# A change to a kernel

A Trainium2 kernel in raw Bass. Each change is traced through the code before it is run; then its result is given, and at the end why.

## The inputs

From the reference program:

~~~python
D_MODEL = 1024
BATCH = 1
SEQ = 512
DEPTH = 1
DEC_BATCH = 8
DEC_SEQ = 4
PAST_LEN = 2048
PAGE_SIZE = 128
DN_HEADS = 8
DN_HEAD_DIM = 128
DN_WIDTH = DN_HEADS * DN_HEAD_DIM
CONV_W = 4
DN_CONV_CH = 3 * DN_WIDTH
DN_CHUNK = 64
NSA_HEADS = 16
NSA_KV_HEADS = 2
NSA_GROUP = NSA_HEADS // NSA_KV_HEADS
NSA_HEAD_DIM = 64
NSA_WIDTH = NSA_HEADS * NSA_HEAD_DIM
NSA_KV_WIDTH = NSA_KV_HEADS * NSA_HEAD_DIM
CMP_BLOCK = 32
CMP_STRIDE = 16
CMP_RATIO = CMP_BLOCK // CMP_STRIDE
SLC_BLOCK = 64
N_SELECT = 16
WINDOW = 512
Q_BLOCK = 64
N_EXPERTS = 64
TOP_K = 6
N_GROUPS = 8
TOPK_GROUPS = 4
D_EXPERT = 256
D_SHARED = 256
ROUTED_SCALE = 2.5
MOE_BLOCK = 128
D_IN_PROJ = 4 * DN_WIDTH + 2 * DN_HEADS + NSA_WIDTH + 6 * NSA_KV_WIDTH + 3 * NSA_HEADS + 2 * D_MODEL
DEEPNORM_ALPHA = (2.0 * DEPTH) ** 0.25
DEEPNORM_BETA = (8.0 * DEPTH) ** -0.25
LN_EPS = 1e-5
RMS_EPS = 1e-6
NEG = -1e30
FORCE_BONUS = 1e6
F32 = jnp.float32
kernel_name = 'hybrid_gdn_nsa_moe_deepnorm_step'
~~~

The reference program's inputs, by name, type and shape:

~~~text
x_prompt: float32 [1, 512, 1024]
x_sample: float32 [8, 4, 1024]
cache_cmp_kv: float32 [1, 160, 128, 2, 2, 64]
cache_slc_kv: float32 [1, 160, 128, 2, 2, 64]
cache_win_kv: float32 [1, 8, 512, 2, 2, 64]
state_delta_S: float32 [1, 8, 8, 128, 128]
state_delta_conv: float32 [1, 8, 3, 3072]
page_table: int32 [8, 16]
w_in: float32 [1, 1024, 8000]
dn_conv_w: float32 [1, 4, 3072]
dn_A_log: float32 [1, 8]
dn_dt_bias: float32 [1, 8]
dn_norm_w: float32 [1, 128]
nsa_cmp_w1: float32 [1, 2, 2048, 64]
nsa_cmp_pos: float32 [1, 2, 32, 64]
nsa_cmp_w2: float32 [1, 2, 64, 64]
w_out: float32 [1, 1024, 1024]
ln1_g: float32 [1, 1024]
ln1_b: float32 [1, 1024]
w_router: float32 [1, 1024, 64]
b_router: float32 [1, 64]
w_exp_gate: float32 [1, 64, 1024, 256]
w_exp_up: float32 [1, 64, 1024, 256]
w_exp_down: float32 [1, 64, 256, 1024]
w_sh_gate: float32 [1, 1024, 256]
w_sh_up: float32 [1, 1024, 256]
w_sh_down: float32 [1, 256, 1024]
ln2_g: float32 [1, 1024]
ln2_b: float32 [1, 1024]
~~~

## The kernel

This version passes the check below. Parts that the changes do not touch are left out, as marked.

~~~python
from contextlib import ExitStack
import numpy as np
import concourse.bass as bass
from concourse import mybir
D = 1024
NP_TOK = 512
NB, NT = 8, 4
NS_TOK = NB * NT
NTOK = NP_TOK + NS_TOK
PAST, PAGE, NPOOL = 2048, 128, 160
NPG = PAST // PAGE
H, DH = 8, 128
CH = 3 * H * DH
QH, KVH, G, HD = 16, 2, 8, 64
WIN = 512
NE, DE = 64, 256
ALPHA = 2.0 ** 0.25
NEG = -1e30
P = 128
KD = D // P
NTILE = 5
# ... lines 22 to 27 left out
NCMP_P = 31
NCMP_S = 127
NBLK = 33
TOP_K = 6
ROUTED_SCALE = 2.5
ARENA = 38720
FIXED = 3
WIDE = [0, 1, 2] + [7 + 5 * n for n in range(1)]
FAR = 8192
RING = 6
GRING = 20
# ... lines 39 to 124 left out
def build(nc, io):
# ... lines 126 to 128 left out
    AX = mybir.AxisListType
    ctx = ExitStack()
    with ctx:
        def sb(name, shape, dt=fp32):
            return ctx.enter_context(nc.sbuf_tensor(name, shape, dt))
        def sem(name):
            taken.append(nc.alloc_semaphore(name=f"{name}_{stage[0]}"))
            return taken[-1]
# ... lines 137 to 154 left out
        hT = sb("hT", [P, KD, NTOK])
        kvt = sb("kvt", [P, NTILE, KVW])
        ident = sb("ident", [P, P])
# ... lines 158 to 166 left out
        arena = sb("arena", [P, ARENA])
        psum = ctx.enter_context(nc.psum_tensor("bank", [P, 8 * 512], fp32))
        banks = [psum[:, i * 512:(i + 1) * 512] for i in range(8)]
# ... lines 170 to 182 left out
        b.at = ARENA - RING * D
        wh = [b(KD, P) for _ in range(RING)]
        b.at = 0
# ... lines 186 to 196 left out
        rn = b(2, NTOK)
        gb = b(2, NTILE, P)
        kbT = b(NTOK)
        eg = b(NTOK)
        qgT = b(NTOK)
# ... lines 202 to 218 left out
        oT = b(NTOK)
        sgz = b(2, NTOK)
        cg = b(3, 27)
        assert b.at <= ARENA - RING * D, b.at
        q = Carve()
        qA = q(QH, NP_TOK)
        mgB = q(8, NTOK)
# ... lines 226 to 232 left out
        low = q.at
        q.at = low
# ... lines 235 to 244 left out
        assert q.at <= ARENA - RING * D
# ... lines 246 to 249 left out
        assert q.at <= tail
        q.at = tail
# ... lines 252 to 256 left out
        assert q.at <= ARENA, q.at
        q.at = low
# ... lines 259 to 269 left out
        at = q.at
        PTp.append(q(2, 5 * 512))
        assert q.at <= few, (q.at, few)
        q.at = at
        cmp_bias = q(4, QH, NCMP_P)
        sc_c = q(2, QH, 32)
        assert q.at <= at + 5 * 1024
        bf16 = mybir.dt.bfloat16
        flat = [v.rearrange("p k n -> p (k n)") for v in (xT, qA)]
        q.at = low
# ... lines 280 to 285 left out
        assert q.at <= few, (q.at, few)
        q.at = few
# ... lines 288 to 294 left out
        assert q.at <= tail, (q.at, tail)
        q.at = tail
# ... lines 297 to 299 left out
        assert q.at <= ARENA, q.at
        pages_at = lambda v: v.rearrange("p (g c) -> p g c", c=512)
        early = arena[:, 8192 + 8 * NTOK + NTILE * QH * 3:][:, 0:4 * 512]
# ... lines 303 to 311 left out
        spare.at = 0
        spare_flat = kvt.rearrange("p t c -> p (t c)")
        def sp_(*shape):
            n = width(shape)
            ap = spare_flat[:, spare.at:spare.at + n]
            spare.at += n
            assert spare.at <= 4 * KVW, spare.at
# ... lines 319 to 357 left out
        d.at = KD * NTOK
        x1 = d(NTILE, D)
        lnw = d(4, D)
# ... lines 361 to 363 left out
        slots, slots_half, room, far = lists[:, 0:P], lists[:, P:2 * P], lists[:, 2 * P:2 * P + NE], lists[:, 2 * P + NE:]
        bnst = d(2, 6)
        lnst = d(4)
        keep_d = d.at
        wout = [v[:, 0:KD // 2 * D].rearrange("p (k n) -> p k n", n=D) for v in flat]
        wr = d(KD, NE)
        brow = d(NE)
        tokens = d(NTILE, 3)
        before8 = d(G, G)
        routing = d(2 * NE + 2)
        rt = [d(NTILE, NE) for _ in range(6)]
# ... lines 375 to 380 stand in the diff
        shd = d(2, D)
        shs = [d(DE) for _ in range(3)]
        loads_end = d.at
        d.at = keep_d + 4000
        d.at = loads_end - 2048 - 3 * DE - 4096
# ... lines 386 to 390 left out
        key = d(NE)
        perm = d(NE)
        ranks = d(2)
# ... lines 394 to 415 stand in the diff
        y_rows = nc.dram_tensor("y_rows", (NTOK * TOP_K, D), fp32).ap()
        tk = {n: sb(n, [P, NTILE, H]) for n in ("beta", "gg", "gcum", "bg", "kd", "glast", "hbeta", "tmpa", "tmpb", "tmpc")}
        hb = sb("hb", [P, 2, H])
        page_ids = sb("page_ids", [1, NB * NPG], mybir.dt.int32)
        page_all = sb("page_all", [P, NB * NPG], mybir.dt.int32)
        pair_ids = sb("pair_ids", [P, NGRP], mybir.dt.int32)
# ... lines 422 to 430 left out
        def tok(t):
            return (t * P, P if t < 4 else NS_TOK)
# ... lines 433 to 440 left out
        xt_banked = sem("xt_banked")
# ... lines 442 to 502 left out
        h_ready = sem("h_ready")
# ... lines 504 to 508 left out
        def _(sp):
            for t, (name, dst) in enumerate((("ident", ident[:, :]), ("tri", tri[:, :]), ("tri_s", tri_s[:, :]),
# ... lines 511 to 515 left out
            w = io["w_in"][0].rearrange("(k p) n -> p k n", p=P)
# ... lines 517 to 540 left out
            blocks = [COL_QKV, COL_QKV + D, COL_QKV + 2 * D, COL_Z, COL_MG]
# ... lines 542 to 576 left out
        def _(pe):
            mm, tr = nc.tensor.matmul, nc.tensor.transpose
            pe.wait_ge(consts_in, 16 * 7)
            pe.wait_ge(x_in, 32)
            for t in range(NTILE):
                _, n = tok(t)
                for half in range(2):
# ... lines 584 to 586 left out
                    for k in range(4):
                        last = tr(banks[i % 2][:, k * P:k * P + n], xrow[0:n, t, (4 * half + k) * P:(4 * half + k + 1) * P],
                                  ident[0:n, 0:n])
                    last.then_inc(xt_banked, 1)
            pe.wait_ge(xt_ready, 2 * NTILE)
            pe.wait_ge(wkv_in, 32)
            for t in range(NTILE):
                t0, n = tok(t)
# ... lines 595 to 610 left out
            tr(banks[5][:, 0:96], y[0:96, 0, 0:P], ident[0:96, 0:96]).then_inc(cw_banked, 1)
# ... lines 612 to 637 left out
            def delta(h):
# ... lines 639 to 675 left out
                tr(b6[0:32, P:2 * P], act[:, 2, S0:], ident[:, :]).then_inc(tok_banked, 1)
# ... lines 677 to 692 left out
                tr(b6[0:32, 0:32], U[0:32, 4, 0:32], ident[0:32, 0:32]).then_inc(t_banked, 1)
# ... lines 694 to 761 left out
        def _(sc):
            actv = nc.scalar.activation
            step = Steps(sc, act_step)
            for t in range(NTILE):
                t0, n = tok(t)
                for half in range(2):
                    i = 2 * t + half
                    sc.wait_ge(xt_banked, i + 1)
# ... lines 770 to 825 left out
            def delta(h):
# ... lines 827 to 834 left out
                if h >= 1:
                    sc.wait_ge(h_ready, h)
# ... lines 837 to 1185 left out
        def _(pe):
            mm, tr = nc.tensor.matmul, nc.tensor.transpose
# ... lines 1188 to 1401 left out
            def acc_turned(job):
                pe.wait_ge(od_saved, job + 1)
                bank = turn_bank()
                tr(bank[0:HD, 0:P], acc[:, SAMPLE_JOBS[job][0]], ident[:, :]).then_inc(tr_banked, 1)
            def kept_turned(job):
# ... lines 1407 to 1409 left out
                tr(bank[0:32, 0:P], kept[:, pair % 2, 0:32], ident[:, :]).then_inc(tr_banked, 1)
# ... lines 1411 to 1720 left out
        def _(pool):
# ... lines 1722 to 1727 left out
            for g in range(NGRP):
# ... lines 1729 to 1731 left out
                nc.gpsimd.indirect_dma_start(out=ring[:, g % GRING], out_offset=None, in_=pair_pool,
                                             in_offset=bass.IndirectOffsetOnAxis(ap=pair_ids[:, g:g + 1], axis=0),
                                             bounds_check=NPOOL * 64 - 1, oob_is_err=False).then_inc(page_in[g % GRING], 16)
            slc_pool = io["cache_slc_kv"][0].rearrange("n (j b) s h d -> (n j) (b s h d)", b=2)
            def page_pair(seq, g):
                nc.gpsimd.indirect_dma_start(out=seq_rows[seq][g], out_offset=None, in_=slc_pool,
                                             in_offset=bass.IndirectOffsetOnAxis(ap=pair_ids[:, seq * 8 + g:seq * 8 + g + 1], axis=0),
                                             bounds_check=NPOOL * 64 - 1, oob_is_err=False).then_inc(slc_in[seq], 16)
# ... lines 1740 to 1769 left out
        def _(dve):
# ... lines 1771 to 1826 left out
            wide = lambda v: v.rearrange("p (h o) -> p h o", o=1).to_broadcast([P, QH, NCMP_P])
            def cmp_max(t):
# ... lines 1829 to 1835 left out
                step(V.tensor_tensor(live, live, wide(cst[t % 2]), ALU.subtract), cs_max)
            def cmp_share(t):
                live, c = sc_c[:, t % 2, :, 0:NCMP_P], cst[t % 2]
                dve.wait_ge(cs_exp, t + 1)
                step(V.tensor_reduce(c, live, AX.X, ALU.add))
                step(V.reciprocal(c, c))
                step(V.scalar_tensor_tensor(c, c, cmp_any[:, t:t + 1], g4[:, t, :, 0], ALU.mult, ALU.mult))
                step(V.tensor_tensor(live, live, wide(c), ALU.mult), cs_ready)
# ... lines 1844 to 1892 left out
            def merge(p):
                dve.wait_ge(vals_banked, p + 1)
                step(V.tensor_tensor(mgB[:, p, 0:NP_TOK], banks[6], mgB[:, p, 0:NP_TOK], ALU.mult), acc_used)
                V.tensor_tensor(hT[:, p, 0:NP_TOK], hT[:, p, 0:NP_TOK], mgB[:, p, 0:NP_TOK], ALU.add)
# ... lines 1897 to 1932 left out
            def job_max(job):
# ... lines 1934 to 1952 left out
                V.tensor_reduce(neg_s[:, b:b + 1], low_s[:, b, 0:nc_ + 1], AX.X, ALU.min).then_inc(sd_max, 1)
# ... lines 1954 to 1985 left out
            step(V.tensor_reduce(gate, g3.rearrange("p a (h b) -> p a b h", b=3), AX.X, ALU.add))
# ... lines 1987 to 2002 left out
            step(V.tensor_tensor(hT[:, :, NP_TOK:], hT[:, :, NP_TOK:], mgB[:, :, NP_TOK:], ALU.add), of_ready)
# ... lines 2004 to 2010 left out
        sh_in = sem("sh_in")
        o_banked = sem("o_banked")
        res_ready = sem("res_ready")
# ... lines 2014 to 2019 stand in the diff
        lg_banked = sem("lg_banked")
        sc_exp = sem("sc_exp")
        lg_saved = sem("lg_saved")
        mask_ready = sem("mask_ready")
# ... lines 2024 to 2030 left out
        first_in = sem("first_in")
# ... lines 2032 to 2041 left out
        def _(sp):
            sp.dma_start(x1[:, 0:4, :], io["x_prompt"][0].rearrange("(t p) d -> p t d", p=P)).then_inc(d_in, 16)
            sp.dma_start(x1[0:NS_TOK, 4, :], io["x_sample"].rearrange("b t d -> (b t) d")).then_inc(d_in, 16)
            for n, name in enumerate(("ln1_g", "ln1_b", "ln2_g", "ln2_b")):
                sp.dma_start(lnw[:, n], io[name].to_broadcast([P, D])).then_inc(d_in, 16)
            sp.dma_start(wr, io["w_router"][0].rearrange("(k p) n -> p k n", p=P)).then_inc(r_in, 16)
            sp.dma_start(brow, io["b_router"].to_broadcast([P, NE])).then_inc(r_in, 16)
            sp.dma_start(before8, io["before8"].rearrange("p (a b) -> p a b", a=G)).then_inc(r_in, 16)
            sp.dma_start(tokens, io["tokens"].rearrange("p (t c) -> p t c", c=3)).then_inc(r_in, 16)
            sp.dma_start(routing, io["routing"]).then_inc(r_in, 16)
            sp.dma_start(lists, io["lists"]).then_inc(r_in, 16)
            sp.dma_start(shgu[:, :, 0:DE], io["w_sh_gate"][0].rearrange("(k p) n -> p k n", p=P)).then_inc(sh_in, 16)
            sp.dma_start(shgu[:, :, DE:], io["w_sh_up"][0].rearrange("(k p) n -> p k n", p=P)).then_inc(sh_in, 16)
# ... lines 2055 to 2068 stand in the diff
            sp.wait_ge(first_in, 16 * 9)
        @block.tensor
        def _(pe):
            mm, tr = nc.tensor.matmul, nc.tensor.transpose
            for t in range(NTILE):
                t0, n = tok(t)
                if t >= 2:
                    pe.wait_ge(res_ready, 2 * (t - 1))
                for half in range(2):
                    for k in range(KD):
                        last = mm(banks[2 * (t % 2) + half][0:n, :], hT[:, k, t0:t0 + n], wout[k // 4][:, k % 4, half * 512:half * 512 + 512],
                                  start=(k == 0), stop=(k == KD - 1))
                last.then_inc(o_banked, 1)
            for t in range(NTILE):
                t0, n = tok(t)
                pe.wait_ge(x1_ready, t + 1)
                for half in range(2):
# ... lines 2086 to 2088 left out
                    for k in range(4):
                        last = tr(banks[4 + i % 2][:, k * P:k * P + n], x1[0:n, t, (4 * half + k) * P:(4 * half + k + 1) * P], ident[0:n, 0:n])
# ... lines 2091 to 2093 left out
            for t in range(NTILE):
                t0, n = tok(t)
                for k in range(KD):
                    last = mm(banks[6][0:n, t * NE:(t + 1) * NE], xT[:, k, t0:t0 + n], wr[:, k], start=(k == 0), stop=(k == KD - 1))
            last.then_inc(lg_banked, 1)
            pe.wait_ge(sh_in, 48)
            for t in range(NTILE):
                t0, n = tok(t)
                if t >= 1:
                    pe.wait_ge(s_h_ready, t)
                for k in range(KD):
                    last = mm(banks[0][0:n, :], xT[:, k, t0:t0 + n], shgu[:, k], start=(k == 0), stop=(k == KD - 1))
                last.then_inc(s_gu_banked, 1)
                pe.wait_ge(s_h_ready, t + 1)
                for f in range(2):
                    last = tr(banks[1][:, f * P:f * P + n], shs[1][0:n, f * P:f * P + P], ident[0:n, 0:n])
# ... lines 2110 to 2126 left out
            for t in range(NTILE):
                last = tr(banks[4 + t // 4][:, t % 4 * P:t % 4 * P + P], maskg[:, t].rearrange("p a e -> p (a e)"), ident[:, :])
# ... lines 2129 to 2141 left out
                last = mm(banks[7][:, 320:384], ones[:, :], mask[:, u], start=(u == 0), stop=(u == 4))
            last.then_inc(pos_banked, 1)
        @block.scalar
# ... lines 2145 to 2155 stand in the diff
                    i = 2 * t + half
                    sc.wait_ge(x1t_banked, i + 1)
                    actv(xT[:, 4 * half:4 * half + 4, t0:t0 + n], banks[4 + i % 2][:, :].rearrange("p (k n) -> p k n", k=4)[:, :, 0:n],
# ... lines 2159 to 2161 left out
            for t in range(NTILE):
                n = tok(t)[1]
                sc.wait_ge(s_gu_banked, t + 1)
                actv(shs[0][0:n], banks[0][0:n, 0:DE], ACT.Silu).then_inc(s_sg_ready, 1)
# ... lines 2166 to 2172 left out
        def _(dve):
# ... lines 2174 to 2176 left out
            def norm(t, i, gain, done):
                n = tok(t)[1]
                for half in range(2):
                    step(V.bn_stats(bnst[0:n, half], x1[0:n, t, half * 512:half * 512 + 512]))
                step(V.bn_aggr(lnst[0:n, 0:2], bnst[0:n]), var_ready)
                dve.wait_ge(rstd_ready, i + 1)
                step(V.tensor_scalar(x1[0:n, t], x1[0:n, t], lnst[0:n, 0:1], lnst[0:n, 3:4], ALU.subtract, ALU.mult))
                step(V.tensor_tensor(x1[0:n, t], x1[0:n, t], lnw[0:n, gain], ALU.mult))
                step(V.tensor_tensor(x1[0:n, t], x1[0:n, t], lnw[0:n, gain + 1], ALU.add), done)
            for t in range(NTILE):
                n = tok(t)[1]
                dve.wait_ge(o_banked, t + 1)
                for half in range(2):
                    cs = slice(half * 512, half * 512 + 512)
                    step(V.scalar_tensor_tensor(x1[0:n, t, cs], x1[0:n, t, cs], ALPHA, banks[2 * (t % 2) + half][0:n, :], ALU.mult, ALU.add), res_ready)
                norm(t, t, 0, x1_ready)
            dve.wait_ge(lg_banked, 1)
            dve.wait_ge(r_in, 96)
            score, sel_, tmp, tmp2, pre, pre2 = rt
            mask = sel_
            step(V.memset(score[:, 4], 0.0))
            step(V.tensor_copy(score[:, 0:4], banks[6][:, 0:4 * NE].rearrange("p (t e) -> p t e", e=NE)))
            step(V.tensor_copy(score[0:NS_TOK, 4], banks[6][0:NS_TOK, 4 * NE:5 * NE]), lg_saved)
            dve.wait_ge(x1_out, 16 * NTILE)
            for t in range(NTILE):
                n = tok(t)[1]
                dve.wait_ge(s_gu_banked, t + 1)
                dve.wait_ge(s_sg_ready, t + 1)
                step(V.tensor_tensor(shs[1][0:n], shs[0][0:n], banks[0][0:n, DE:], ALU.mult), s_h_ready)
                dve.wait_ge(s_y_banked, t + 1)
                for half in range(2):
                    cs = slice(half * 512, half * 512 + 512)
                    step(V.scalar_tensor_tensor(x1[0:n, t, cs], x1[0:n, t, cs], ALPHA, banks[2 + half][0:n, :], ALU.mult, ALU.add), s_y_added)
# ... lines 2210 to 2213 left out
            for t in range(NTILE):
                for g in range(G):
# ... lines 2216 to 2218 left out
            wide = gs.rearrange("p t (o i) -> p t o i", o=1).to_broadcast([P, NTILE, G, G])
            tall = gs.rearrange("p t (j o) -> p t j o", o=1).to_broadcast([P, NTILE, G, G])
            step(V.tensor_tensor(gr[0], wide, tall, ALU.is_gt))
            step(V.tensor_tensor(gr[1], wide, tall, ALU.is_equal))
            step(V.tensor_tensor(gr[1], gr[1], before8.rearrange("p (o j) i -> p o j i", o=1).to_broadcast([P, NTILE, G, G]), ALU.mult))
            step(V.tensor_tensor(gr[0], gr[0], gr[1], ALU.add))
            step(V.tensor_reduce(gs, gr[0], AX.X, ALU.add))
            step(V.tensor_scalar(gs, gs, 3.5, NEG, ALU.is_gt, ALU.mult))
            eight = lambda v: v.rearrange("p t (g j) -> p (t g) j", j=8)
            step(V.tensor_tensor(eight(sel_), eight(sel_), gs.rearrange("p t (g o) -> p (t g) o", o=1).to_broadcast([P, NTILE * G, 8]), ALU.add))
# ... lines 2229 to 2232 left out
            step(V.tensor_reduce(cnt, tmp, AX.X, ALU.add))
# ... lines 2234 to 2246 left out
            step(V.tensor_reduce(cnt, G_, AX.X, ALU.add))
# ... lines 2248 to 2263 left out
            step(V.tensor_reduce(ranks[:, 1:2], key, AX.X, ALU.add))
# ... lines 2265 to 2286 left out
            step(V.tensor_reduce(cnt[0:1, 0:1], key[0:1], AX.X, ALU.max))
            step(V.tensor_scalar(over_i[0:1, 0:1], cnt[0:1, 0:1], 0.0, None, ALU.is_gt))
        block_ctx.close()
# ... lines 2290 to 2296 stand in the diff
        onehot_ready = sem("onehot_ready")
        list_banked = sem("list_banked")
        vals_ready = sem("vals_ready")
        list_ready = sem("list_ready")
        xt_banked = sem("xt_banked")
# ... lines 2302 to 2305 left out
        h_ready = sem("h_ready")
        ht_banked = sem("ht_banked")
        ht_saved = sem("ht_saved")
        y_banked = sem("y_banked")
        ys_a = sem("ys_a")
# ... lines 2311 to 2316 stand in the diff
        def _(sp):
            def refill(i, b):
                sp.wait_ge(gu_banked, i + 1)
# ... lines 2320 to 2328 stand in the diff
            refill(NE - 4, 0)
        @block.gpsimd
        def _(pool):
            x1_halves = x1_rows.rearrange("n (h d) -> (n h) d", h=2)
# ... lines 2333 to 2345 stand in the diff
                if wide:
# ... lines 2347 to 2365 stand in the diff
        @block.tensor
        def _(pe):
            mm, tr = nc.tensor.matmul, nc.tensor.transpose
            def make_list(i):
                pe.wait_ge(onehot_ready, i + 1)
                if i >= 1:
                    pe.wait_ge(vals_ready, i)
                for t in range(NTILE):
# ... lines 2374 to 2385 stand in the diff
                if i >= 3:
                    pe.wait_ge(we_in[b], 32 * (i // 3))
                pe.wait_ge(xt_saved_a, i + 1)
                if i >= 1:
                    pe.wait_ge(h_ready, i)
                if i in WIDE:
# ... lines 2392 to 2402 stand in the diff
                if i >= 1:
                    pe.wait_ge(ht_saved, i)
                for f in range(2):
                    if i in WIDE:
                        last = tr(banks[3][:, f * P:(f + 1) * P], hid[:, f * P:(f + 1) * P], ident[:, :])
                    else:
                        last = tr(banks[3][:, f * 64:(f + 1) * 64], hid[64:P, f * P:(f + 1) * P], ident[64:P, 64:P])
                last.then_inc(ht_banked, 1)
            def down(i):
                b = i % 3
                if i >= 3:
                    pe.wait_ge(wd_in[b], 16 * (i // 3))
# ... lines 2415 to 2418 left out
                for f in range(2):
                    for n in range(2):
                        cols = slice(n * 512, n * 512 + 512)
                        if i in WIDE:
                            last = mm(banks[4 + n], hidT[:, f], wde[b][:, f, cols], start=(f == 0), stop=(f == 1))
                        else:
# ... lines 2425 to 2432 stand in the diff
                if i >= 1:
                    down(i - 1)
# ... lines 2435 to 2442 stand in the diff
            actv = nc.scalar.activation
            def save_rows(i):
                sc.wait_ge(xt_banked, i + 1)
                actv(xgT[:, 0:4], banks[0].rearrange("p (k n) -> p k n", k=4), ACT.Copy).then_inc(xt_saved_a, 1)
            def save_out(i):
                sc.wait_ge(y_banked, i + 1)
                if i >= 2:
                    sc.wait_ge(y_out[i % 2], 16 * (i // 2))
                actv(ys[i % 2][:, 0:512], banks[4] if i in WIDE else banks[4 + i % 2], ACT.Copy).then_inc(ys_a, 1)
            save_rows(0)
            for i in range(NE):
                sc.wait_ge(gu_banked, i + 1)
                if i >= 1:
                    sc.wait_ge(h_ready, i)
                if i in WIDE:
                    actv(sg, banks[2][:, 0:DE], ACT.Silu).then_inc(sg_ready, 1)
                else:
                    actv(sg[64:P], banks[2][0:64, 0:DE], ACT.Silu).then_inc(sg_ready, 1)
# ... lines 2461 to 2469 left out
        def _(dve):
            V = nc.vector
            def match(i):
                if i >= 2:
                    dve.wait_ge(list_banked, i - 1)
                which = slots if i in WIDE else slots_half
                V.tensor_tensor(onehot[i % 2], which.rearrange("p (o s) -> p o s", o=1).to_broadcast([P, NTILE, P]),
# ... lines 2477 to 2490 stand in the diff
            def save_out(i):
                dve.wait_ge(y_banked, i + 1)
                if i >= 2:
# ... lines 2494 to 2520 stand in the diff
        xg_in = sem("xg_in")
        y_out = sem("y_out")
        pool_turns = sem("pool_turns")
# ... lines 2524 to 2528 left out
        vals_ready = sem("vals_ready")
        room_used = sem("room_used")
        list_ready = sem("list_ready")
        xt_banked = sem("xt_banked")
# ... lines 2533 to 2535 left out
        h_ready = sem("h_ready")
# ... lines 2537 to 2542 left out
        PASSES = (NTOK + P - 1) // P - 1
        def for_each_expert(eng, expert, before=None):
# ... lines 2545 to 2549 left out
                    with eng.Fori(0, NE) as e:
                        expert(e, r * NE + e + 1)
        @block.sync
# ... lines 2553 to 2561 stand in the diff
        @block.gpsimd
        def _(pool):
            def expert(e, n):
                pool.wait_ge(list_ready, n)
                pool.sem_inc(pool_turns, 1)
                nc.gpsimd.indirect_dma_start(out=xg[0], out_offset=None, in_=x1_rows,
                                             in_offset=bass.IndirectOffsetOnAxis(ap=rows_i[:, 0, 0:1], axis=0),
                                             bounds_check=NTOK - 1, oob_is_err=False).then_inc(xg_in, 16)
                pool.wait_ge(ys_ready, n)
                pool.sem_inc(pool_turns, 1)
                nc.gpsimd.indirect_dma_start(out=y_rows, out_offset=bass.IndirectOffsetOnAxis(ap=rows_i[:, 0, 1:2], axis=0),
                                             in_=ys[0], in_offset=None,
                                             bounds_check=NTOK * TOP_K - 1, oob_is_err=False).then_inc(y_out, 16)
                pool.wait_ge(y_out, n * 16)
# ... lines 2576 to 2578 left out
        def _(pe):
            mm, tr = nc.tensor.matmul, nc.tensor.transpose
            def expert(e, n):
                pe.wait_ge(onehot_ready, n)
                for t in range(NTILE):
                    last = mm(banks[7][:, 0:9], onehot[0][:, t], Rb[:, t, :, bass.ds(e, 1)].rearrange("p c o -> p (c o)"),
                              start=(t == 0), stop=(t == NTILE - 1))
                last.then_inc(list_banked, 1)
                pe.wait_ge(xg_in, n * 16)
                for k in range(KD):
                    last = tr(banks[k // 4][:, k % 4 * P:(k % 4 + 1) * P], xg[0][:, k * P:(k + 1) * P], ident[:, :])
                last.then_inc(xt_banked, 1)
# ... lines 2591 to 2597 stand in the diff
                    last = tr(banks[3][:, f * P:(f + 1) * P], hid[:, f * P:(f + 1) * P], ident[:, :])
                last.then_inc(ht_banked, 1)
                pe.wait_ge(ht_saved, n)
                for half in range(2):
                    for f in range(2):
                        last = mm(banks[4 + half][:, :], hidT[:, f], wde[0][:, f, half * 512:half * 512 + 512], start=(f == 0), stop=(f == 1))
# ... lines 2604 to 2606 left out
        def _(sc):
            actv = nc.scalar.activation
            def expert(e, n):
                sc.wait_ge(xt_banked, n)
                actv(xgT[:, 0:4], banks[0][:, :].rearrange("p (k n) -> p k n", k=4), ACT.Copy)
                actv(xgT[:, 4:8], banks[1][:, :].rearrange("p (k n) -> p k n", k=4), ACT.Copy).then_inc(xt_saved, 1)
                sc.wait_ge(gu_banked, n)
                actv(sg, banks[2][:, 0:DE], ACT.Silu).then_inc(sg_ready, 1)
# ... lines 2615 to 2618 left out
        def _(dve):
# ... lines 2620 to 2624 left out
            def expert(e, n):
                V.tensor_tensor(onehot[0], slots.rearrange("p (o s) -> p o s", o=1).to_broadcast([P, NTILE, P]),
                                pos[:, :, bass.ds(e, 1)].to_broadcast([P, NTILE, P]), ALU.is_equal).then_inc(onehot_ready, 1)
                dve.wait_ge(list_banked, n)
                V.tensor_reduce(vals[:, 0], banks[7][:, 0:9].rearrange("p (a c) -> p c a", a=3), AX.X, ALU.add).then_inc(vals_ready, 1)
                dve.wait_ge(vals_ready, n)
# ... lines 2631 to 2637 stand in the diff
                dve.wait_ge(y_out, n * 16)
                dve.sem_inc(dve_turns, 1)
            V.tensor_tensor(pos, pos, room.rearrange("p (o e) -> p o e", o=1).to_broadcast([P, NTILE, NE]), ALU.subtract).then_inc(room_used, 1)
# ... lines 2641 to 2657 left out
        def _(sp):
            def store(t):
                sp.wait_ge(out_ready, t + 1)
                dst = io["out0"][0, t * P:(t + 1) * P] if t < 4 else io["out1"].rearrange("b t d -> (b t) d")
                sp.dma_start(dst, x1[0:tok(t)[1], t]).then_inc(out_done, 16)
            for t in range(NTILE):
                t0, n = tok(t)
                if t >= 2:
                    store(t - 2)
                sp.dma_start(y6[t % 2][0:n], y_view[t0:t0 + n]).then_inc(y_in[t % 2], 16)
# ... lines 2668 to 2671 left out
        def _(sc):
            actv = nc.scalar.activation
            step = Steps(sc, act_step)
            for t in range(NTILE):
                n = tok(t)[1]
# ... lines 2677 to 2680 left out
        def _(dve):
            step = Steps(dve, dve_step)
            V = nc.vector
            def norm(t, i, gain, done):
                n = tok(t)[1]
                for half in range(2):
                    step(V.bn_stats(bnst[0:n, half], x1[0:n, t, half * 512:half * 512 + 512]))
                step(V.bn_aggr(lnst[0:n, 0:2], bnst[0:n]), var_ready)
                dve.wait_ge(rstd_ready, i + 1)
                step(V.tensor_scalar(x1[0:n, t], x1[0:n, t], lnst[0:n, 0:1], lnst[0:n, 3:4], ALU.subtract, ALU.mult))
                step(V.tensor_tensor(x1[0:n, t], x1[0:n, t], lnw[0:n, gain], ALU.mult))
                step(V.tensor_tensor(x1[0:n, t], x1[0:n, t], lnw[0:n, gain + 1], ALU.add), done)
            for t in range(NTILE):
                n = tok(t)[1]
# ... lines 2695 to 2697 left out
                for k in range(3):
                    step(V.tensor_tensor(x1[0:n, t], x1[0:n, t], y[0:n, k], ALU.add))
                norm(t, t, 2, out_ready)
        block_ctx.close()
INS = ["x_prompt", "x_sample", "cache_cmp_kv", "cache_slc_kv", "cache_win_kv", "state_delta_S", "state_delta_conv",
       "page_table", "w_in", "dn_conv_w", "dn_A_log", "dn_dt_bias", "dn_norm_w", "nsa_cmp_w1", "nsa_cmp_pos", "nsa_cmp_w2",
       "w_out", "ln1_g", "ln1_b", "w_router", "b_router", "w_exp_gate", "w_exp_up", "w_exp_down",
       "w_sh_gate", "w_sh_up", "w_sh_down", "ln2_g", "ln2_b"]
KV = (2, KVH, HD)
OUTS = [(1, NP_TOK, D), (NB, NT, D),
# ... lines 2708 to 2713 left out
    arrays, io = {}, {}
# ... lines 2715 to 2718 left out
        io[name] = nc.dram_tensor(f"in_{name}", v.shape, mybir.dt.from_np(v.dtype), kind="ExternalInput").ap()
# ... lines 2720 to 2724 left out
~~~

## The check

Each version is built for the chip and then run in the instruction-level simulator with its race detector on. The run must end, and the outputs must be finite and agree with the reference within bounds. A version can fail by a data race, a semaphore race, a deadlock, NaN or inf, wrong values, a read of memory that it has not written, or a refusal by the build. The simulator fills memory that was never written with NaN and refuses most reads of bytes that still belong to an earlier tile.

## Change 1, to the kernel above

~~~diff
--- before.py
+++ after.py
@@ -375,6 +375,8 @@
         m8 = d(NTILE, G, 8)
         gs = d(NTILE, G)
         gr = [d(NTILE, G, G) for _ in range(2)]
+        stage_at = d.at - 5 * NTILE * NE - NTILE * G * 8 - NTILE * G - 2 * NTILE * G * G
+        x1p = [arena[:, stage_at + n * D:stage_at + n * D + D] for n in range(2)]
         v8 = d(NTILE, 8)
         cnt = d(NTILE)
         shgu = d(KD, 2 * DE)
@@ -394,22 +396,22 @@
         assert d.at <= loads_end - 2048 - 3 * DE
         d.at = ARENA - 2 * (KD * 2 * DE + 2 * D)
         assert loads_end <= d.at, (loads_end, d.at)
-        wgu = [d(KD, 2 * DE), d(KD, 2 * DE), hT.rearrange("p k n -> p (k n)")[:, 0:KD * 2 * DE].rearrange("p (k n) -> p k n", k=KD)]
+        wgu = [d(2, KD, DE), d(2, KD, DE), hT.rearrange("p k n -> p (k n)")[:, 0:KD * 2 * DE].rearrange("p (a k n) -> p a k n", a=2, k=KD)]
         wde = [d(2, D), d(2, D), spare_flat[:, 0:2 * D].rearrange("p (k n) -> p k n", k=2)]
         d.at = keep_d
         onehot = [d(NTILE * P // 2).bitcast(bf16).rearrange("p (t s) -> p t s", t=NTILE) for _ in range(2)]
-        xg = [d(D), d(D)]
+        xg = [d(D), d(D), d(D)]
         xgT = d(KD, P)
         sg = d(DE)
         hid = d(DE)
         hidT = d(2, P)
         ys = [d(D), d(D)]
-        vals = d(4, 3)
+        vals = d(6, 3)
         assert d.at <= ARENA - 2 * (KD * 2 * DE + 2 * D)
         d.at = keep_d
         y6 = [d(TOP_K, D), d(TOP_K, D)]
         assert d.at <= ARENA
-        rows_i = sb("rows_i", [P, 4, 2], mybir.dt.int32)
+        rows_i = sb("rows_i", [P, 6, 2], mybir.dt.int32)
         over_i = sb("over_i", [1, 1], mybir.dt.int32)
         expert_ids = sb("expert_ids", [1, NE], mybir.dt.int32)
         x1_rows = nc.dram_tensor("x1_rows", (NTOK, D), fp32).ap()
@@ -2014,6 +2016,7 @@
         var_ready = sem("var_ready")
         rstd_ready = sem("rstd_ready")
         x1_ready = sem("x1_ready")
+        x1p_ready = sem("x1p_ready")
         x1_out = sem("x1_out")
         x1t_banked = sem("x1t_banked")
         x1t_ready = sem("x1t_ready")
@@ -2055,14 +2058,14 @@
             sp.dma_start(shd, io["w_sh_down"][0].rearrange("(k p) n -> p k n", p=P)).then_inc(sh_in, 16)
             def first_weights(i):
                 for n, name in enumerate(("w_exp_gate", "w_exp_up")):
-                    sp.dma_start(wgu[i][:, :, n * DE:(n + 1) * DE], io[name][0, i].rearrange("(k p) n -> p k n", p=P)).then_inc(first_in, 16)
-                sp.dma_start(wde[i], io["w_exp_down"][0, i].rearrange("(k p) n -> p k n", p=P)).then_inc(first_in, 16)
+                    sp.dma_start(wgu[i][:, n], io[name][0, i].rearrange("(p k) n -> p k n", p=P)).then_inc(first_in, 16)
+                sp.dma_start(wde[i], io["w_exp_down"][0, i].rearrange("(p k) n -> p k n", p=P)).then_inc(first_in, 16)
             first_weights(0)
             first_weights(1)
             for t in range(NTILE):
                 t0, n = tok(t)
-                sp.wait_ge(x1_ready, t + 1)
-                sp.dma_start(x1_rows[t0:t0 + n], x1[0:n, t]).then_inc(x1_out, 16)
+                sp.wait_ge(x1p_ready, t + 1)
+                sp.dma_start(x1_rows[t0:t0 + n], x1p[t % 2][0:n]).then_inc(x1_out, 16)
             sp.wait_ge(o_banked, NTILE)
             first_weights(2)
             sp.wait_ge(x1_out, 16 * NTILE)
@@ -2145,11 +2148,20 @@
         def _(sc):
             actv = nc.scalar.activation
             step = Steps(sc, act_step)
+            def reorder(t):
+                n = tok(t)[1]
+                sc.wait_ge(x1_ready, t + 1)
+                if t >= 2:
+                    sc.wait_ge(x1_out, 16 * (t - 1))
+                actv(x1p[t % 2][0:n].rearrange("p (k q) -> p k q", k=KD), x1[0:n, t].rearrange("p (q k) -> p k q", k=KD), ACT.Copy).then_inc(x1p_ready, 1)
             for t in range(NTILE):
                 n = tok(t)[1]
                 sc.wait_ge(var_ready, t + 1)
                 step(actv(lnst[0:n, 2:3], lnst[0:n, 1:2], ACT.Ln, bias=eps[0:n, 1:2]))
                 actv(lnst[0:n, 3:4], lnst[0:n, 2:3], ACT.Exp, scale=-0.5).then_inc(rstd_ready, 1)
+                if t >= 1:
+                    reorder(t - 1)
+            reorder(NTILE - 1)
             for t in range(NTILE):
                 t0, n = tok(t)
                 for half in range(2):
@@ -2290,7 +2302,7 @@
         end_block()
         we_in = [sem(f"we_in{n}") for n in range(3)]
         wd_in = [sem(f"wd_in{n}") for n in range(3)]
-        xg_in = [sem("xg_in0"), sem("xg_in1")]
+        xg_in = [sem(f"xg_in{n}") for n in range(3)]
         y_out = [sem("y_out0"), sem("y_out1")]
         xg_zeroed = sem("xg_zeroed")
         pool_turns = sem("pool_turns")
@@ -2311,6 +2323,8 @@
         ys_v = sem("ys_v")
         block_ctx = ExitStack()
         block = block_ctx.enter_context(nc.Block())
+        by_pair = lambda v: v.rearrange("p (q f) -> p q f", f=2)
+        by_row = lambda v: v.rearrange("p (f q) -> p q f", f=2)
         def wide_before(i):
             return len([w for w in WIDE if w < i])
         @block.sync
@@ -2320,9 +2334,9 @@
                 e = sp.value_load(expert_ids[0:1, bass.ds(i + 3, 1)], min_val=0, max_val=NE - 1)
                 one = bass.ds(e, 1)
                 for n, name in enumerate(("w_exp_gate", "w_exp_up")):
-                    sp.dma_start(wgu[b][:, :, n * DE:(n + 1) * DE], io[name][0, one].rearrange("o (k p) n -> p (o k) n", p=P)).then_inc(we_in[b], 16)
+                    sp.dma_start(wgu[b][:, n], io[name][0, one].rearrange("o (p k) n -> p (o k) n", p=P)).then_inc(we_in[b], 16)
                 sp.wait_ge(y_banked, i + 1)
-                sp.dma_start(wde[b], io["w_exp_down"][0, one].rearrange("o (k p) n -> p (o k) n", p=P)).then_inc(wd_in[b], 16)
+                sp.dma_start(wde[b], io["w_exp_down"][0, one].rearrange("o (p k) n -> p (o k) n", p=P)).then_inc(wd_in[b], 16)
             with sp.Fori(0, (NE - 3) // 3) as it:
                 for b in range(3):
                     refill(3 * it + b, b)
@@ -2333,13 +2347,13 @@
             y_halves = y_rows.rearrange("n (h d) -> (n h) d", h=2)
             def gather(i):
                 pool.wait_ge(list_ready, i + 1)
-                if i >= 2:
-                    pool.wait_ge(xt_banked, i - 1)
+                if i >= 3:
+                    pool.wait_ge(xt_banked, i - 2)
                 pool.sem_inc(pool_turns, 1)
                 wide = i in WIDE
-                nc.gpsimd.indirect_dma_start(out=xg[i % 2] if wide else xg[i % 2][:, 0:512], out_offset=None, in_=x1_rows if wide else x1_halves,
-                                             in_offset=bass.IndirectOffsetOnAxis(ap=rows_i[:, i % 4, 0:1], axis=0),
-                                             bounds_check=NTOK * (1 if wide else 2) - 1, oob_is_err=False).then_inc(xg_in[i % 2], 16)
+                nc.gpsimd.indirect_dma_start(out=xg[i % 3] if wide else xg[i % 3][:, 0:512], out_offset=None, in_=x1_rows if wide else x1_halves,
+                                             in_offset=bass.IndirectOffsetOnAxis(ap=rows_i[:, i % 6, 0:1], axis=0),
+                                             bounds_check=NTOK * (1 if wide else 2) - 1, oob_is_err=False).then_inc(xg_in[i % 3], 16)
             def scatter(i):
                 pool.wait_ge(ys_a, i + 1)
                 wide = i in WIDE
@@ -2347,19 +2361,19 @@
                     pool.wait_ge(ys_v, wide_before(i) + 1)
                 pool.sem_inc(pool_turns, 1)
                 nc.gpsimd.indirect_dma_start(out=y_rows if wide else y_halves,
-                                             out_offset=bass.IndirectOffsetOnAxis(ap=rows_i[:, i % 4, 1:2], axis=0),
+                                             out_offset=bass.IndirectOffsetOnAxis(ap=rows_i[:, i % 6, 1:2], axis=0),
                                              in_=ys[i % 2] if wide else ys[i % 2][:, 0:512], in_offset=None,
                                              bounds_check=NTOK * TOP_K * (1 if wide else 2) - 1, oob_is_err=False).then_inc(y_out[i % 2], 16)
-            for u in range(2):
+            for u in range(3):
                 nc.gpsimd.memset(xg[u], 0.0).then_inc(xg_zeroed, 1)
-            pool.wait_ge(xg_zeroed, 2)
-            gather(0)
-            gather(1)
+            pool.wait_ge(xg_zeroed, 3)
+            for i in range(3):
+                gather(i)
             for i in range(NE):
                 if i >= 1:
                     scatter(i - 1)
-                if i + 2 < NE:
-                    gather(i + 2)
+                if i + 3 < NE:
+                    gather(i + 3)
             scatter(NE - 1)
             pool.wait_ge(y_out[0], 16 * NE // 2)
             pool.wait_ge(y_out[1], 16 * NE // 2)
@@ -2374,12 +2388,12 @@
                     last = mm(banks[7][:, 0:9], onehot[i % 2][:, t], Rb[:, t, :, i], start=(t == 0), stop=(t == NTILE - 1))
                 last.then_inc(list_banked, 1)
             def turn(i):
-                pe.wait_ge(xg_in[i % 2], 16 * (i // 2 + 1))
+                pe.wait_ge(xg_in[i % 3], 16 * (i // 3 + 1))
                 if i >= 1:
                     pe.wait_ge(xt_saved_a, i)
                     pe.wait_ge(xt_saved_v, max(wide_before(i), 1))
                 for k in range(KD if i in WIDE else 4):
-                    last = tr(banks[k // 4][:, k % 4 * P:(k % 4 + 1) * P], xg[i % 2][:, k * P:(k + 1) * P], ident[:, :])
+                    last = tr(banks[k // 4][:, k % 4 * P:(k % 4 + 1) * P], xg[i % 3][:, k * P:(k + 1) * P], ident[:, :])
                 last.then_inc(xt_banked, 1)
             def gate_up(i):
                 b = i % 3
@@ -2392,11 +2406,11 @@
                     pe.wait_ge(xt_saved_v, wide_before(i) + 1)
                 for k in range(KD):
                     if i in WIDE:
-                        last = mm(banks[2], xgT[:, k], wgu[b][:, k], start=(k == 0), stop=(k == KD - 1))
+                        last = mm(banks[2].rearrange("p (a n) -> p a n", a=2), xgT[:, k], wgu[b][:, :, k], start=(k == 0), stop=(k == KD - 1))
                     else:
                         for n in range(2):
                             last = mm(banks[2][n * 64:n * 64 + 64, 0:DE], xgT[:, k % 4, k // 4 * 64:k // 4 * 64 + 64],
-                                      wgu[b][:, k, n * DE:n * DE + DE], start=(k == 0), stop=(k == KD - 1))
+                                      wgu[b][:, n, k], start=(k == 0), stop=(k == KD - 1))
                 last.then_inc(gu_banked, 1)
             def turn_hidden(i):
                 pe.wait_ge(h_ready, i + 1)
@@ -2425,8 +2439,8 @@
                             last = mm(banks[4 + i % 2][n * 64:n * 64 + 64, :], hidT[:, 0, f * 64:f * 64 + 64], wde[b][:, f, cols],
                                       start=(f == 0), stop=(f == 1))
                 last.then_inc(y_banked, 1)
-            make_list(0)
-            make_list(1)
+            for i in range(3):
+                make_list(i)
             turn(0)
             for i in range(NE):
                 gate_up(i)
@@ -2435,8 +2449,8 @@
                 turn_hidden(i)
                 if i + 1 < NE:
                     turn(i + 1)
-                if i + 2 < NE:
-                    make_list(i + 2)
+                if i + 3 < NE:
+                    make_list(i + 3)
             down(NE - 1)
         @block.scalar
         def _(sc):
@@ -2477,14 +2491,14 @@
                                 pos[:, :, i:i + 1].to_broadcast([P, NTILE, P]), ALU.is_equal).then_inc(onehot_ready, 1)
             def keep_list(i):
                 dve.wait_ge(list_banked, i + 1)
-                if i >= 4:
-                    dve.wait_ge(y_out[i % 2], 16 * (i // 2 - 1))
-                V.tensor_reduce(vals[:, i % 4], banks[7][:, 0:9].rearrange("p (a c) -> p c a", a=3), AX.X, ALU.add).then_inc(vals_ready, 1)
+                if i >= 6:
+                    dve.wait_ge(y_out[i % 2], 16 * (i // 2 - 2))
+                V.tensor_reduce(vals[:, i % 6], banks[7][:, 0:9].rearrange("p (a c) -> p c a", a=3), AX.X, ALU.add).then_inc(vals_ready, 1)
                 dve.wait_ge(vals_ready, i + 1)
                 if i in WIDE:
-                    V.tensor_scalar(rows_i[:, i % 4], vals[:, i % 4, 0:2], -0.5, FAR / 2.0, ALU.mult, ALU.add).then_inc(list_ready, 1)
+                    V.tensor_scalar(rows_i[:, i % 6], vals[:, i % 6, 0:2], -0.5, FAR / 2.0, ALU.mult, ALU.add).then_inc(list_ready, 1)
                 else:
-                    V.tensor_scalar(rows_i[:, i % 4], vals[:, i % 4, 0:2], -1.0, far, ALU.mult, ALU.add).then_inc(list_ready, 1)
+                    V.tensor_scalar(rows_i[:, i % 6], vals[:, i % 6, 0:2], -1.0, far, ALU.mult, ALU.add).then_inc(list_ready, 1)
             def save_rows(i):
                 dve.wait_ge(xt_banked, i + 1)
                 V.tensor_copy(xgT[:, 4:8], banks[1].rearrange("p (k n) -> p k n", k=4)).then_inc(xt_saved_v, 1)
@@ -2494,27 +2508,28 @@
                     dve.wait_ge(y_out[i % 2], 16 * (i // 2))
                 V.tensor_copy(ys[i % 2][:, 512:], banks[5]).then_inc(ys_v, 1)
             match(0)
-            keep_list(0)
             match(1)
-            keep_list(1)
-            match(2)
+            for i in range(3):
+                keep_list(i)
+                match(i + 2)
             save_rows(0)
             for i in range(NE):
                 dve.wait_ge(sg_ready, i + 1)
                 if i >= 1:
                     dve.wait_ge(ht_banked, i)
                 if i in WIDE:
-                    V.scalar_tensor_tensor(hid, sg, vals[:, i % 4, 2:3], banks[2][:, DE:], ALU.mult, ALU.mult).then_inc(h_ready, 1)
+                    V.scalar_tensor_tensor(by_row(hid), by_pair(sg), vals[:, i % 6, 2:3], by_pair(banks[2][:, DE:]), ALU.mult, ALU.mult).then_inc(h_ready, 1)
                 else:
-                    V.scalar_tensor_tensor(hid[64:P], sg[64:P], vals[64:P, i % 4, 2:3], banks[2][64:P, 0:DE], ALU.mult, ALU.mult).then_inc(h_ready, 1)
+                    V.scalar_tensor_tensor(by_row(hid[64:P]), by_pair(sg[64:P]), vals[64:P, i % 6, 2:3], by_pair(banks[2][64:P, 0:DE]),
+                                           ALU.mult, ALU.mult).then_inc(h_ready, 1)
                 if i >= 1 and i - 1 in WIDE:
                     save_out(i - 1)
                 if i + 1 in WIDE:
                     save_rows(i + 1)
                 if i + 3 < NE:
-                    match(i + 3)
-                if i + 2 < NE:
-                    keep_list(i + 2)
+                    keep_list(i + 3)
+                if i + 5 < NE:
+                    match(i + 5)
         block_ctx.close()
         end_block()
         w_in = sem("w_in")
@@ -2553,9 +2568,9 @@
         def _(sp):
             def expert(e, n):
                 one = bass.ds(sp.value_load(expert_ids[0:1, bass.ds(e, 1)], min_val=0, max_val=NE - 1), 1)
-                sp.dma_start(wgu[0][:, :, 0:DE], io["w_exp_gate"][0, one].rearrange("o (k p) n -> p (o k) n", p=P)).then_inc(w_in, 16)
-                sp.dma_start(wgu[0][:, :, DE:], io["w_exp_up"][0, one].rearrange("o (k p) n -> p (o k) n", p=P)).then_inc(w_in, 16)
-                sp.dma_start(wde[0], io["w_exp_down"][0, one].rearrange("o (k p) n -> p (o k) n", p=P)).then_inc(w_in, 16)
+                sp.dma_start(wgu[0][:, 0], io["w_exp_gate"][0, one].rearrange("o (p k) n -> p (o k) n", p=P)).then_inc(w_in, 16)
+                sp.dma_start(wgu[0][:, 1], io["w_exp_up"][0, one].rearrange("o (p k) n -> p (o k) n", p=P)).then_inc(w_in, 16)
+                sp.dma_start(wde[0], io["w_exp_down"][0, one].rearrange("o (p k) n -> p (o k) n", p=P)).then_inc(w_in, 16)
                 sp.wait_ge(y_banked, n)
                 sp.sem_inc(sp_turns, 1)
             for_each_expert(sp, expert)
@@ -2591,7 +2606,7 @@
                 pe.wait_ge(w_in, n * 48)
                 pe.wait_ge(xt_saved, n)
                 for k in range(KD):
-                    last = mm(banks[2][:, :], xgT[:, k], wgu[0][:, k], start=(k == 0), stop=(k == KD - 1))
+                    last = mm(banks[2].rearrange("p (a n) -> p a n", a=2), xgT[:, k], wgu[0][:, :, k], start=(k == 0), stop=(k == KD - 1))
                 last.then_inc(gu_banked, 1)
                 pe.wait_ge(h_ready, n)
                 for f in range(2):
@@ -2631,7 +2646,7 @@
                 V.tensor_scalar(rows_i[:, 0], vals[:, 0, 0:2], -0.5, FAR / 2.0, ALU.mult, ALU.add).then_inc(list_ready, 1)
                 dve.wait_ge(sg_ready, n)
                 dve.wait_ge(list_ready, n)
-                V.scalar_tensor_tensor(hid, sg, vals[:, 0, 2:3], banks[2][:, DE:], ALU.mult, ALU.mult).then_inc(h_ready, 1)
+                V.scalar_tensor_tensor(by_row(hid), by_pair(sg), vals[:, 0, 2:3], by_pair(banks[2][:, DE:]), ALU.mult, ALU.mult).then_inc(h_ready, 1)
                 dve.wait_ge(y_banked, n)
                 V.tensor_copy(ys[0][:, 0:512], banks[4][:, :])
                 V.tensor_copy(ys[0][:, 512:], banks[5][:, :]).then_inc(ys_ready, 1)
~~~

### Trace

1. The diff, in order.
   - `x1p`: two 1024-column views of the arena from `stage_at`.
   - `wgu` becomes `[2, KD, DE]`. `xg` gets a third slot, and `vals` and `rows_i` go to 6 slots.
   - A new semaphore, `x1p_ready`.
   - Weight loads use `(p k)` instead of `(k p)`. The store to `x1_rows` reads `x1p[t % 2]`.
   - ScalarE gains `reorder(t)`.
   - `xg_in` becomes three semaphores. Helpers `by_pair` and `by_row` are added.
   - Pool gathers run three ahead. PE, DVE and Pool slots are renumbered, and list making runs three ahead.
   - The fallback loop takes the same weight layout.

2. Feature order. `reorder` writes position `k*128+q` from `x1[q*8+k]`, so transposed chunk k holds feature `q*8+k` on partition q. `"(p k) n -> p k n"` puts weight row `p*8+k` on partition p. These agree. A narrow gather takes halves of a row, chunks 0–3 and 4–7, and `xgT[:, k % 4, k // 4 * 64 ...]` indexes them the same way. The router still transposes `x1` itself. The fallback gathers from the same `x1_rows` with the same `wgu` layout, so it is consistent too.

3. Hidden order. `by_row(hid)` at (q,f) is column `f*128+q`, and `by_pair(sg)` at (q,f) is column `2q+f`. Then `hidT[:, f]` on partition q is feature `2q+f`, which is row `2p+k` of `wde`. The narrow and fallback forms have the same shapes, [.,128,2]. VectorE has one tensor input from PSUM, so the operand limit in the Trainium skill's PSUM page holds.

4. Legality of `(o k)`, where o has size 1 and its stride is no longer eight k strides. The printed `Rb[...bass.ds(e, 1)].rearrange("p c o -> p (c o)")` also merges a size-1 dim whose stride does not chain, so this grouping is accepted. The wide matmul writes 2×256 fp32 = 512 columns of bank 2, one bank, from a [128,2,256] moving operand.

5. Space. `stage_at` goes back 1600+320+40+640 = 2600 columns, to the start of `rt[1]`; 2048 are used, so `score` = `rt[0]` is untouched. The loads take at least 10,660 columns after `keep_d`, and `loads_end <= 26432`, so `keep_d` is at most about 15,770. The expert buffers need 640+3072+1024+256+256+256+2048+18 = 7570, reaching about 23,340 and staying below 26,432.

6. Can DVE write `rt[1]` and up while a store still reads `x1p`? Before the shared-expert loop stands `dve.wait_ge(x1_out, 16 * NTILE)`, a total of all five stores. The printed earlier writes go to `score` only. The in-place `x1` update comes after the same wait, and each store follows its `reorder`, so ScalarE's reads of `x1` are also covered. Closed.

7. Expert lists.
   - Start: match 0, match 1, keep 0, match 2, keep 1, match 3, keep 2, match 4. `match(4)` needs `list_banked` 3, which `make_list(2)` gives after `vals_ready` 2. No cycle.
   - Trip 0: DVE's `keep_list(3)` needs `list_banked` 4. PE reaches `make_list(3)` after `turn(1)`, which needs gather 1, already issued. `match(5)` needs 4.
   - Middle, i=10: `keep_list(13)` waits `y_out[1] >= 16*4`, meaning scatters 1,3,5,7, and slot 13%6=1 was last used by 7. `match(15)` waits `list_banked` 14, which frees the buffer that list 13 used.
   - Last: lists stop at 63, and match 63 comes at i=58.

8. Can several scatters in flight feed one `y_out` wait? `save_out(i)` waits `y_out[i % 2] >= 16*(i//2)` before it refills `ys`, so scatter i follows the completion of scatter i-2. One scatter per semaphore is in flight at a time. Closed.

9. Gathers: `gather(3)` needs `xt_banked` 1, and `turn(0)` had waited on `xg_in[0] >= 16`. So each `xg_in` has one gather outstanding, even with three running ahead. Pool at i=1 runs scatter 0 then gather 4, while `turn(2)` uses gather 2, issued at the start. At the end, i=60 gathers 63 and turn 63 comes in PE trip 62. No deadlock here.

10. `x1p` slots. ScalarE: `if t >= 2: sc.wait_ge(x1_out, 16 * (t - 1))`. SP: `sp.wait_ge(x1p_ready, t + 1)` then the store with `.then_inc(x1_out, 16)`. Question: does 16 on `x1_out` mean store 0 has finished?
    - Trip t=1: `reorder(0)` makes `x1p_ready` 1 and SP issues store 0 from slot 0.
    - Trip t=2: `reorder(1)` makes `x1p_ready` 2 and SP issues store 1 from slot 1. Neither `reorder(1)` nor SP waits on `x1_out` first.
    - Trip t=3: `reorder(2)` waits `x1_out >= 16`, then overwrites slot 0.
    Stores 0 and 1 may both be in flight, and both raise `x1_out`.

11. Does the common SP queue order them? The Trainium skill's DMA page says a DMA is spread over up to 16 engines that finish independently, each adding 1. Two DMAs in flight on one semaphore can therefore meet the first's threshold with the second's early increments; the page asks for one semaphore per in-flight slot. With 128 rows both stores use 16 engines, so, say, 15 increments from store 0 and 1 from store 1 make 16. Slot 0 may then be overwritten while one engine of store 0 still reads it.

12. The later trips repeat it. `reorder(3)` waits 32 with stores 1 and 2 possibly out, and `reorder(4)` waits 48 with stores 2 and 3. Before the change `x1_out` was waited on, in the printed lines, only at its full 80, where a mixture does no harm. No intermediate wait stands between the two issues on SP: `first_weights(2)` and the 80 wait come after the loop.

13. Weighing. Layouts, list look-ahead, space and the final `x1_out` total all hold. The fault is `x1_out` used as a per-slot signal with two stores outstanding, first at `reorder(2)`. The dependence is structural: the wait at 16 can be met by increments of different DMAs. Overwriting slot 0 would be a consequent data race, but the ambiguous wait is met first. The forecast is a semaphore race on `x1_out`; a simulator that completes the stores whole and in order would leave the values right, which is the remaining doubt.

Verdict before the run: it fails with a semaphore race (chance of passing: 17 in 100).

### Result

The version failed with a semaphore race.

~~~text
SemaphoreRace: Activation (I-10485) waits for semaphore $112 x1_out_2 >= 16, which can be met by SP (I-10126) (incremented it to 16) and also by SP (I-10128) (incremented it to 32): on hardware the wait may pass after either.
~~~

## Trying a fix

Steps 10 and 11 found this fault. The Activation wait for 16 is the one in `reorder(2)`; SP's I-10126 and I-10128 are stores 0 and 1, both outstanding on `x1_out`. Completing each store before SP issues the next keeps every threshold tied to one prefix, and keeps the full-total waits.

~~~diff
--- before.py
+++ after.py
@@ -2066,4 +2066,6 @@
                 t0, n = tok(t)
                 sp.wait_ge(x1p_ready, t + 1)
+                if t >= 1:
+                    sp.wait_ge(x1_out, 16 * t)
                 sp.dma_start(x1_rows[t0:t0 + n], x1p[t % 2][0:n]).then_inc(x1_out, 16)
             sp.wait_ge(o_banked, NTILE)
~~~

Store t is issued only after stores 0 to t-1 have raised `x1_out` to 16*t, so the waits at 16, 32 and 48 each name completed stores. Store 0 needs no new wait, and each later one waits only for earlier work, so no cycle arises. Both slots stay, so `reorder(t)` may still overlap store t-1. The total stays 80. The doubt is a second fault hidden behind this early race, in the list look-ahead or the new layouts. Chance of passing: 77 in 100.

The patched version passed the check.

The pass confirms that with one store outstanding the intermediate waits are unambiguous, and it shows no second fault in the look-ahead or layouts; the patched version was not run on a chip. The patch cures the fault but adds more order than needed: stores t-1 and t, which use different slots, may no longer be in flight together. `reorder(t)` may still overlap store t-1. A semaphore for each of the two slots would also leave each intermediate wait one meaning, and would let those two stores overlap.

## Why change 1 failed

The deciding rule is on the Trainium skill's DMA page: a DMA's semaphore counts up to 16 engines that finish independently, so a later DMA's early increments can fill an earlier one's threshold. Before the change the printed waits on `x1_out` were only at 80, which needs all five stores.

By that page a chip could overwrite slot 0 while one engine still reads it and store wrong rows; not run.

The trace in hindsight. Steps 10 and 11 decided it. Step 12's "No intermediate wait stands between the two issues on SP" holds for waits on `x1_out` alone: `sp.wait_ge(x1p_ready, t + 1)` stands there. The numbers recount: 2600 columns, 7570 buffer columns, 64 at `keep_list(13)`, thresholds 16, 32 and 48. The message settles the doubt in step 13 whether the checker separates the two stores. The later pass shows that the layouts, list look-ahead and space of steps 2 to 9 raise nothing in the simulator. The data race that step 13 calls consequent is closed in the patched version: store t is issued only once the stores before it are complete, so `reorder(t)` can pass only after store t-2 has finished.

To carry over. When a change adds an intermediate wait on a DMA semaphore that was waited on only at its total, check how many DMAs on it can be in flight at that wait; with two staging slots, either each slot has its own semaphore, or a DMA that the wait does not count must be ordered after that wait or after the completion of the DMAs that it counts.
